# A change to a kernel

A Trainium2 kernel in raw Bass. Each change is traced through the code before it is run; then its result is given, and at the end why.

## The inputs

From the reference program:

~~~python
D_MODEL = 1024
BATCH = 1
SEQ = 256
DEPTH = 2
CHUNK = 64
Q_BLOCK = 128
N_A_LAYERS = DEPTH // 2
N_B_LAYERS = DEPTH - N_A_LAYERS
DIFF_HEAD_DIM = 64
DIFF_V_DIM = 2 * DIFF_HEAD_DIM
DIFF_HEADS = D_MODEL // DIFF_V_DIM
DIFF_WIDTH = DIFF_HEADS * DIFF_V_DIM
MLA_NOPE_DIM = 128
MLA_ROPE_DIM = 64
MLA_V_DIM = 128
MLA_HEADS = D_MODEL // MLA_V_DIM
MLA_Q_RANK = 384
MLA_KV_RANK = 256
ROPE_BASE = 10000.0
N_EXPERTS = 32
N_GROUPS = 8
TOP_K = 2
EXPERT_FF = 256
NORM_EPS = 1e-5
DEEPNORM_ALPHA = (2 * DEPTH) ** 0.25
DEEPNORM_BETA = (8 * DEPTH) ** -0.25
kernel_name = 'hybrid_diffattn_mla_moe_deepnorm'
_drawn_inputs = setup_inputs
def setup_inputs(seed: int = 0) -> dict:
    key = jax.random.key(seed)
    ks = jax.random.split(key, 19)
    d = D_MODEL
    def nrm(k, shape, scale):
        return jax.random.normal(k, shape, dtype=jnp.float32) * scale
    return {
        'x': nrm(ks[0], (BATCH, SEQ, d), 1.0),
        'diff_w_qkv': nrm(ks[1], (N_A_LAYERS, d, 3 * DIFF_WIDTH), d ** -0.5),
        'diff_lambda': nrm(ks[2], (N_A_LAYERS, 4, DIFF_HEAD_DIM), 0.1),
        'diff_subln_g': 1.0 + nrm(ks[3], (N_A_LAYERS, DIFF_V_DIM), 0.01),
        'diff_w_o': nrm(ks[4], (N_A_LAYERS, DIFF_WIDTH, d), DEEPNORM_BETA * DIFF_WIDTH ** -0.5),
        'mla_w_kv_a': nrm(ks[5], (d, MLA_KV_RANK + MLA_ROPE_DIM), d ** -0.5),
        'mla_kv_norm_g': 1.0 + nrm(ks[6], (MLA_KV_RANK,), 0.01),
        'mla_w_kv_b': nrm(ks[7], (MLA_KV_RANK, MLA_HEADS * (MLA_NOPE_DIM + MLA_V_DIM)), MLA_KV_RANK ** -0.5),
        'mla_w_q_a': nrm(ks[8], (N_B_LAYERS, d, MLA_Q_RANK), d ** -0.5),
        'mla_q_norm_g': 1.0 + nrm(ks[9], (N_B_LAYERS, MLA_Q_RANK), 0.01),
        'mla_w_q_b': nrm(ks[10], (N_B_LAYERS, MLA_Q_RANK, MLA_HEADS * (MLA_NOPE_DIM + MLA_ROPE_DIM)), MLA_Q_RANK ** -0.5),
        'mla_w_o': nrm(ks[11], (N_B_LAYERS, MLA_HEADS * MLA_V_DIM, d), DEEPNORM_BETA * (MLA_HEADS * MLA_V_DIM) ** -0.5),
        'router_w': nrm(ks[12], (d, N_EXPERTS), d ** -0.5),
        'router_b': nrm(ks[13], (N_EXPERTS,), 0.01),
        'moe_w_gate': nrm(ks[14], (DEPTH, N_EXPERTS, d, EXPERT_FF), d ** -0.5),
        'moe_w_up': nrm(ks[15], (DEPTH, N_EXPERTS, d, EXPERT_FF), d ** -0.5),
        'moe_w_down': nrm(ks[16], (DEPTH, N_EXPERTS, EXPERT_FF, d), DEEPNORM_BETA * EXPERT_FF ** -0.5),
        'ln_g': 1.0 + nrm(ks[17], (DEPTH, 2, d), 0.01),
        'ln_b': nrm(ks[18], (DEPTH, 2, d), 0.01),
    }
def setup_inputs(seed=0):
    import zlib
    import numpy as np
    out = dict(_drawn_inputs(seed))
    spreads = {}
    factors = {'diff_subln_g': 8.0, 'mla_kv_norm_g': 8.0, 'mla_q_norm_g': 8.0}
    for name, (base, spread) in spreads.items():
        noise = np.random.default_rng([zlib.crc32(name.encode()), seed]).standard_normal(out[name].shape)
        drawn = base * np.exp(spread * noise) if base else spread * noise
        out[name] = jnp.asarray(drawn.astype(out[name].dtype))
    for name, factor in factors.items():
        out[name] = (out[name] * factor).astype(out[name].dtype)
    return out
~~~

## The kernel

This version passes the check below. Parts that the changes do not touch are left out, as marked.

~~~python
import math
from contextlib import ExitStack
import numpy as np
import concourse.bass as bass
from concourse import mybir
F32 = mybir.dt.float32
F32R = mybir.dt.float32r
BF16 = mybir.dt.bfloat16
I32 = mybir.dt.int32
ALU = mybir.AluOpType
ACT = mybir.ActivationFunctionType
AX = mybir.AxisListType
P = 128
SEQ = 256
TT = SEQ // P
D = 1024
KD = D // P
# ... lines 18 to 25 left out
EXPERTS, GROUPS, FF = 32, 8, 256
PER_GROUP = EXPERTS // GROUPS
WIN = 64
PAIRS = EXPERTS // 2
SETS = PAIRS // 2 + 1
SLOTS = 3
KEY = 1024
NSLOT = 2 * SEQ
BLOCKS = NSLOT // WIN
# ... lines 35 to 41 stand in the diff
GATE_PARTS = (2, 5, 8)
LAST_UP_PARTS = (3, 6, 8)
RESIDUAL_PAIRS = (4, 6, 8, 10)
# ... lines 45 to 59 left out
GU = KD * FF
DN = (FF // P) * D
SLOT = 4 * GU + 2 * DN
# ... lines 63 to 69 left out
def swapped(i):
    return i >= 2 and i % 2 == 0
def expert(i, j):
    return 2 * i + (1 - j if swapped(i) else j)
def shape_constants():
# ... lines 75 to 92 left out
    turned = np.array([swapped(i) for i in pairs])
# ... lines 94 to 108 left out
class Phase:
    def __init__(self, sems, totals, layer):
        self.sems, self.totals, self.layer = sems, totals, layer
    def __getitem__(self, name):
        return self.sems[name]
    def __call__(self, name, n):
        return self.sems[name], n + self.layer * self.totals[name]
def build(nc, consts, x, diff_w_qkv, diff_lambda, diff_subln_g, diff_w_o, mla_w_kv_a, mla_kv_norm_g, mla_w_kv_b,
          mla_w_q_a, mla_q_norm_g, mla_w_q_b, mla_w_o, router_w, router_b, moe_w_gate, moe_w_up, moe_w_down,
          ln_g, ln_b, out):
    with ExitStack() as ctx:
# ... lines 120 to 127 left out
        ring, ring_r = zip(*(sb_and_rounded(f"ring{s}", [P, SLOT]) for s in range(SLOTS)))
        xs = sb("x_res", [P, TT, D])
        xT, xT_r = sb_and_rounded("x_T", [P, KD, SEQ])
        work, work_r = sb_and_rounded("work", [P, 8192])
        scratch, scratch_r = sb_and_rounded("scratch", [P, 1920])
# ... lines 133 to 162 left out
        psum = ctx.enter_context(nc.psum_tensor("psum", [P, 8, 512], F32))
# ... lines 164 to 173 left out
        def heads_of(g):
            first = 4 * (g // 6) + 2 * (g % 2)
# ... lines 176 to 220 left out
        sq_junk = work[:, 7808:8192]
        qr_raw = xT[:, 0:4, :].rearrange("p a b -> p (a b)").rearrange("p (t h d) -> p t h d", t=TT, h=HEADS)
        qr_rot = xT[:, 4:8, :].rearrange("p a b -> p (a b)").rearrange("p (t h d) -> p t h d", t=TT, h=HEADS)
        cqT = scratch_r[:, 0:768].rearrange("p (k t) -> p k t", k=QR // P)
        ckvT = scratch_r[:, 768:1280].rearrange("p (k t) -> p k t", k=KVR // P)
# ... lines 226 to 229 left out
        pT = [scratch[:, 768:1152], ring[2][:, 0:384]]
        gb = [a.rearrange("p (s n) -> p s n", s=2) for a in (
# ... lines 232 to 243 stand in the diff
        gate_row = xT[:, 6:8, :]
        diag = scratch[:, 768:1792].rearrange("p (t q n) -> p t q n", t=TT, q=4)
        logit_T = scratch[:, 0:256]
        iota = scratch[:, 256:768]
        comb, comb_b = scratch[:, 0:256], work[:, 7424:7680]
        pick_r, pick_last = work_r[:, 7168:7424], work_r[:, 7424:7680]
        act_s = h_sb = scratch[:, 256:512]
        hT = [scratch[:, a:a + 256].rearrange("p (k c) -> p k c", k=FF // P) for a in (768, 512)]
        window_start = scratch[:, 1792:1792 + EXPERTS]
        g_tmp = scratch[:, 1024:1280]
        y_lo = [work_r[:, 7680:8192], scratch_r[:, 1280:1792]]
        gate_col, gate_col_0, at_col = (small[:, a:a + 1] for a in (16, 17, 18))
        def slot_gu(s, j):
            a = j * 2 * GU
            return ring[s][:, a:a + 2 * GU].rearrange("p (u k f) -> p u k f", u=2, k=KD)
        def slot_pair(s):
            return ring[s][:, 0:4 * GU].rearrange("p (j u k f) -> p j u k f", j=2, u=2, k=KD)
# ... lines 261 to 266 stand in the diff
        x_hi_ready, w_hi_ready, w_lo_ready, w_pool_ready = (
            sem(n) for n in ("x_hi_ready", "w_hi_ready", "w_lo_ready", "w_pool_ready"))
        ld_qkv = [None] + [sem(f"ld_qkv{c}") for c in range(1, 6)]
        ld_qkv0 = [sem(f"ld_qkv0_{q}") for q in range(3)]
        ld_kva, ld_qa, ld_qb, ld_kvb = ld_qkv[1:5]
        ld_gb, x_first, x_second = sem("ld_ln"), sem("x_scaled_first"), sem("x_scaled_second")
        def gb_loaded(l, half=2):
            return ld_gb, 32 * (3 * l + half + 1)
        def scaled(x_sem, l, half=2):
            return x_sem, 3 * l + half + 1
        cast_ready, lam_ready, lam_exp = (sem(n) for n in ("cast_ready", "lam_ready", "lam_exp"))
        totals = {"ps": 4, "sb": KD}
        sems = {n: sem("xt_" + n) for n in totals}
        xt = [Phase(sems, totals, n) for n in range(4)]
# ... lines 281 to 286 left out
        sems = {n: sem(n) for n in totals}
        at = [Phase(sems, totals, l) for l in range(2)]
# ... lines 289 to 294 left out
        sems = {n: sem("ln_" + n) for n in totals}
        ln = [Phase(sems, totals, n) for n in range(4)]
# ... lines 297 to 301 left out
        totals = {"lg_ps": 4, "router_act": 3, "logit": TT + 1, "m_ready": 1, "cnt_sb": 1,
                  "rank_ps": 2, "offs_ready": 1,
                  "pool_prep": 1, "hi_ready": TT, "lo_ps": TT, "lo_ready": TT, "hot_ready": TT, "key_ready": 1, "sort_ps": KD, "sort_act": KD // 2,
                  "sort_dve": KD // 2, "gb_ps": 2, "diag_ready": 4 * TT, "row_ps": TT, "row_sb_a": TT, "row_sb_d": TT,
                  "xg0_ready": 6, "gate_ps": len(GATE_PARTS) + FIRST_JOINT, "xg_ready": 2 * PAIRS - 2, "gu_ps": PAIRS, "s_ready": PAIRS, "h_ready": PAIRS, "ht_ps": PAIRS,
                  "ht_sb": PAIRS, "y0_ps": PAIRS, "y_ps": PAIRS + 1, "y_act": 2 * SETS + 1, "y_dve": 2 * SETS + 1, "g_part": g_parts(PAIRS),
# ... lines 308 to 323 stand in the diff
        out_done = sem("out_done")
        dve_chain, act_chain, pool_chain = sem("dve_chain"), sem("act_chain"), sem("pool_chain")
        def for_pairs_4_up(eng, body):
            with eng.Fori(0, (PAIRS - 4) // (2 * SLOTS)) as it:
                for j in range(2 * SLOTS):
                    body(it * (2 * SLOTS) + (4 + j), 4 + j)
# ... lines 330 to 336 left out
        def overflows(eng, l):
            eng.wait_ge(*mo[l]("offs_ready", 1))
# ... lines 339 to 364 left out
        def _(sp):
# ... lines 366 to 369 left out
            for ld, rows in zip(ld_qkv0, (slice(0, 2), slice(2, 4), slice(4, KD))):
                sp.dma_start(qkv_chunk(ring, 0)[:, rows, :], wq[:, rows, 0:512]).then_inc(ld, 16)
            for c in range(1, 6):
                cols = slice(QKV_COLS[c] * 512, (QKV_COLS[c] + 1) * 512)
                sp.dma_start(qkv_chunk(ring, c), wq[:, :, cols]).then_inc(ld_qkv[c], 16)
                if c == 2:
                    sp.dma_start(cst[:, P:], consts[:, P:CONSTS]).then_inc(ld_cst, 16)
            def load_wo(w, at_):
                sp.dma_start(ring[2][:, at_:at_ + HEADS * D].rearrange("p (h n) -> p h n", h=HEADS),
                             w[0].rearrange("(h p) n -> p h n", p=P)).then_inc(ld_wo, 16)
            sp.wait_ge(qkv_ps, 4)
            load_wo(diff_w_o, wo_a)
# ... lines 382 to 392 stand in the diff
                load_down(l, i, s)
            def load_ln(l):
                for i, w in enumerate((ln_g, ln_b)):
                    sp.dma_start(gb[l][:, i, :], w[l, 1].partition_broadcast(P)).then_inc(ld_gb, 16)
            def moe(l):
                def reload(i, s):
                    sp.wait_ge(*mo[l]("gu_ps", i - 2))
                    load_gate_up(l, i, s)
                    sp.wait_ge(*mo[l]("y_ps", i - 2))
                    load_down(l, i, s)
                def both_experts(w, i):
                    return w[l, 2 * i:2 * i + 2]
                sp.wait_ge(*mo[l]("offs_ready", 1))
# ... lines 406 to 415 stand in the diff
                    sp.dma_start(slot_pair(s)[:, :, 1, ks, :],
                                 both_experts(moe_w_up, i).rearrange("e (p k) f -> p e k f", k=KD)[:, :, ks, :])\
                      .then_inc(rings[l][s]["up"], 16)
                parts = len(GATE_PARTS)
                sp.wait_ge(*mo[l]("gate_ps", parts + 1))
# ... lines 421 to 436 stand in the diff
                sp.wait_ge(*mo[l]("gu_ps", i - 2))
                load_gate_up(l, i, s, (0,))
                for part, ks in enumerate(slice(a, b) for a, b in zip((0,) + LAST_UP_PARTS, LAST_UP_PARTS)):
                    sp.dma_start(slot_pair(s)[:, :, 1, ks, :],
                                 both_experts(moe_w_up, i).rearrange("e (p k) f -> p e k f", k=KD)[:, :, ks, :])\
                      .then_inc((*last_up, rings[l][s]["up"])[part], 16)
                sp.wait_ge(*mo[l]("y_ps", i - 2))
                for c, cols in enumerate(LAST_DOWN_COLS):
                    for j in range(2):
                        sp.dma_start(slot_dn(s, j)[:, :, cols], moe_w_down[l, expert(i, j)]
                                     .rearrange("(p k) n -> p k n", p=P)[:, :, cols])\
                          .then_inc((*last_down, rings[l][s]["dn"])[c], 16)
            def overflow(l, more):
                with sp.If(more):
                    sp.wait_ge(*mo[l]("y_ps", PAIRS + 1))
# ... lines 452 to 461 left out
                    sp.wait_ge(ov[l]["y_ps"], PAIRS * BLOCKS)
# ... lines 463 to 473 left out
            sp.wait_ge(*mo[0]("gu_ps", 14))
            sp.dma_start(qa, mla_w_q_a[0].rearrange("(p k) n -> p k n", k=KD)).then_inc(ld_qa, 16)
            sp.dma_start(kva, mla_w_kv_a.rearrange("(p k) n -> p k n", k=KD)).then_inc(ld_kva, 16)
            sp.wait_ge(*mo[0]("y_ps", 14))
            load_ln(0)
            sp.dma_start(qb, mla_w_q_b[0].rearrange("(k p) n -> p k n", p=P)).then_inc(ld_qb, 16)
            sp.wait_ge(*mo[0]("y_ps", 15))
# ... lines 481 to 484 left out
            sp.wait_ge(*scaled(x_first, 0))
            sp.wait_ge(*scaled(x_second, 0))
# ... lines 487 to 493 left out
            sp.wait_ge(*mo[1]("xg_ready", 2 * PAIRS - 2))
            load_ln(1)
            for c in range(2):
                cols = slice(c * 512, (c + 1) * 512)
                for t, done in ((0, x_second), (1, x_first)):
                    sp.wait_ge(*scaled(done, 1, 2 + c))
# ... lines 500 to 502 left out
        def _(pe):
            def mm(dst, lhsT, rhs, start, stop):
                return pe.matmul(dst, lhsT, rhs, start=start, stop=stop, skip_group_check=True)
# ... lines 506 to 508 left out
            def row_product(l):
                pe.wait_ge(z_ready, TT * l + 1)
                mm(psum[:, ROW_BANK[l], 0:2 * EXPERTS], ones, routing()["rows"], True, True).then_inc(mo[l]["lg_ps"], 1)
# ... lines 512 to 526 left out
            def diff_attention():
# ... lines 528 to 595 left out
                def values(h):
# ... lines 597 to 602 left out
                    bank = psum[:, o_bank(h), 0:SEQ]
# ... lines 604 to 607 left out
                    mm(bank[:, P:SEQ], a[:, 2 * P:3 * P], v[:, 1, hv], False, True).then_inc(s["o_ps"], 1)
# ... lines 609 to 684 left out
            def mla_attention():
# ... lines 686 to 780 left out
                def scores(first):
                    heads = (first, first + 1)
                    if first >= 4:
                        pe.wait_ge(*s("e_ready", 2 * (first - 2)))
# ... lines 785 to 793 left out
                    for h, bank, r in zip(heads, banks, rows):
                        mm(bank[:, P:3 * P], qr[r, h, P:SEQ], krT2[r, :], False, True).then_inc(s["sc_ps"], 1)
# ... lines 796 to 810 left out
                def values(h):
# ... lines 812 to 814 left out
                    bank = psum[:, 4 + h % 2, :]
                    hv = slice(h * P, (h + 1) * P)
                    mm(bank[:, 0:SEQ], v[:, 0, hv], pT[h % 2][:, 0:SEQ], True, False)
                    mm(bank[:, P:SEQ], v[:, 1, hv], pT[h % 2][:, SEQ:3 * P], False, True).then_inc(s["o_ps"], 1)
# ... lines 819 to 848 left out
            def moe(l):
# ... lines 850 to 857 left out
                def parts(t):
# ... lines 859 to 909 left out
                def sort(t, k):
# ... lines 911 to 913 left out
                    if t == TT - 1:
                        last.then_inc(m["sort_ps"], 1)
# ... lines 916 to 924 left out
                    sort(t, KD - 1)
                def rows(t):
# ... lines 927 to 963 stand in the diff
                    return mm(psum[:, 2 * t + c, :], pick[:, t * P:(t + 1) * P], y_lo[c], False, stop)
                def scale_rows(half):
                    pe.wait_ge(*gb_loaded(l, 1))
                    for r, bank in zip((half, 2 + half), GB_BANKS[half]):
                        last = mm(psum[:, bank, :], ones[32 * r:32 * r + 1, :], gb_rows[r], True, True)
                    last.then_inc(m["gb_ps"], 1)
                def combine(n, c):
                    if n == 0:
                        for t in range(TT):
                            pe.wait_ge(*scaled((x_first, x_second)[t], l, c))
                    pe.wait_ge(*m("g_ready", n + 1))
                    pe.wait_ge(*m("y_act", 2 * n + c + 1))
                    pe.wait_ge(*m("y_dve", 2 * n + c + 1))
                    if n == 0:
                        pe.wait_ge(*m("row_sb_a", TT))
                        pe.wait_ge(*m("row_sb_d", TT))
                    for t in range(TT):
# ... lines 981 to 993 stand in the diff
                        pe.wait_ge(*m("h_ready", i + 1))
                        if not first:
                            pe.wait_ge(*m("ht_sb", i))
# ... lines 997 to 1011 stand in the diff
                            for part, (a, b) in enumerate(zip((0,) + LAST_UP_PARTS, LAST_UP_PARTS)):
                                if part < len(last_up):
# ... lines 1014 to 1026 stand in the diff
                            rows(1)
                        elif i == PAIRS - 1:
                            combine(SETS - 2, 0)
                            transpose()
# ... lines 1031 to 1054 stand in the diff
                        for n, cols in enumerate(LAST_DOWN_COLS):
# ... lines 1056 to 1063 stand in the diff
                with pe.If(more_windows):
                    o = ov[l]
                    pe.wait_ge(*m("g_ready", SETS))
                    pe.wait_ge(*m("y_act", 2 * SETS + 1))
                    pe.wait_ge(*m("y_dve", 2 * SETS + 1))
                    pe.sem_inc(o["free"], 1)
# ... lines 1070 to 1077 stand in the diff
                        down_half(0, 0, 0, True, True)
                        down_half(0, 0, 1, True, True).then_inc(o["y_ps"], 1)
                        pe.wait_ge(o["y_act"], n * 2 + 2)
# ... lines 1081 to 1109 left out
        def _(act):
# ... lines 1111 to 1121 left out
            def wo_upper(w, heads):
                for h in heads:
                    act.copy(wo_hi(w, h), wo(ring, w, h)).then_inc(w_hi_ready, 1)
# ... lines 1125 to 1136 left out
            def diff_attention():
                for q in range(4):
                    rows = slice(2 * q, 2 * q + 2)
                    act.wait_ge(*xt[0]("ps", q + 1))
                    act.copy(xT_r[:, rows, :], psum[:, 4 + q, :].rearrange("p (k t) -> p k t", k=2)).then_inc(x_hi_ready, 1)
                    act.wait_ge(ld_qkv0[min(q, 2)], 16)
                    act.copy(w_hi[:, 0, rows, :], qkv_chunk(ring, 0)[:, rows, :]).then_inc(w_hi_ready, 1)
# ... lines 1144 to 1153 left out
                def upper(c, ms):
                    for m in ms:
# ... lines 1156 to 1159 left out
                        act.copy(w_hi[:, c % 2, :, cols], qkv_chunk(ring, c)[:, :, cols]).then_inc(w_hi_ready, 1)
# ... lines 1161 to 1337 left out
            def moe(l):
# ... lines 1339 to 1349 left out
                def upper_part(t):
                    act.wait_ge(*ln[n]("norm", (1, 3)[t]))
                    act.copy(tok_hi[t], xs[:, t, :]).then_inc(m["hi_ready"], 1)
# ... lines 1353 to 1373 left out
                for k in range(0, KD, 2):
                    act.wait_ge(*m("sort_ps", k + 1))
# ... lines 1376 to 1380 left out
                def upper_first(c, ready):
                    act.activation(half(c), psum[:, 4 + c, :], ACT.Copy, scale=gate_col_0).then_inc(ready, 1)
                def upper(n, c, pairs):
                    act.wait_ge(*m(("y0_ps", "y_ps")[c], pairs))
                    act.wait_ge(*m("c_ps", n * 2 + (c - 1)))
                    act.copy(half(c), psum[:, 4 + c, :]).then_inc(m["y_act"], 1)
                def silu(i, first=False):
                    act.wait_ge(*m("gu_ps", i + 1))
                    if not first:
                        act.wait_ge(*m("ht_ps", i))
                    act.activation(act_s, psum[:, 6, 0:FF], ACT.Silu).then_inc(m["s_ready"], 1)
                def transposed(i, b, opening=False):
                    act.wait_ge(*m("ht_ps", i + 1))
                    if not opening:
                        act.wait_ge(*m("y_ps", i - 1))
                    act.copy(hT[b], psum[:, 7, 0:FF].rearrange("p (k c) -> p k c", k=2)).then_inc(m["ht_sb"], 1)
# ... lines 1397 to 1403 left out
                for c in range(2):
                    act.wait_ge(*m(("y0_ps", "y_ps")[c], 1))
# ... lines 1406 to 1423 left out
                act.wait_ge(*m("y0_ps", PAIRS))
                act.wait_ge(*m("c_ps", 2 * (SETS - 1)))
                act.copy(half(0), psum[:, 4, :]).then_inc(m["y_act"], 1)
                for k, cols in enumerate(LAST_DOWN_COLS[1:]):
                    act.wait_ge(*m("y_ps", PAIRS + k))
                    act.copy(y_hi[:, cols], psum[:, LAST_DOWN_BANKS[1 + k], 0:cols.stop - cols.start]).then_inc(m["y_act"], 1)
                with act.If(overflows(act, l)):
                    o = ov[l]
                    def step(i, r, n):
                        act.wait_ge(o["gu"], n + 1)
                        act.activation(act_s, psum[:, 6, 0:FF], ACT.Silu).then_inc(o["s"], 1)
                        act.wait_ge(o["ht_ps"], n + 1)
                        act.copy(hT[0], psum[:, 7, 0:FF].rearrange("p (k c) -> p k c", k=2)).then_inc(o["ht_sb"], 1)
                        act.wait_ge(o["y_ps"], n + 1)
# ... lines 1438 to 1458 left out
        def _(dve):
# ... lines 1460 to 1827 left out
            def moe(l):
# ... lines 1829 to 1914 left out
                def sorted_copy(k):
                    dve.wait_ge(*m("sort_ps", k + 1))
# ... lines 1917 to 1949 left out
                def pick(n):
                    dve.wait_ge(*m("g_part", g_parts(min(2 * n + 1, PAIRS))))
                    dve.tensor_scalar(pick_last if n == SETS - 1 else pick_r, comb, 0.0, None, ALU.is_gt)\
                       .then_inc(m["g_ready"], 1)
                def lower_first(c, ready):
                    dve.scalar_tensor_tensor(out=y_lo[c], in0=psum[:, 4 + c, :], scalar=gate_col_0,
                                             in1=y_hi[:, c * 512:(c + 1) * 512], op0=ALU.mult, op1=ALU.subtract)\
                       .then_inc(ready, 1)
# ... lines 1958 to 1964 left out
                def residual(t, c):
                    cols = slice(c * 512, (c + 1) * 512)
                    dve.wait_ge(*scaled((x_first, x_second)[t], l, c))
                    dve.scalar_tensor_tensor(out=sums[:, t, cols], in0=xs[:, t, cols], scalar=ALPHA,
                                             in1=sums[:, t, cols], op0=ALU.mult, op1=ALU.add)
                def hidden(i):
                    dve.wait_ge(*m("s_ready", i + 1))
                    up = psum[:, 6, FF:2 * FF]
                    if i == 0:
                        dve.tensor_tensor(h_sb, up, act_s, ALU.mult).then_inc(m["h_ready"], 1)
                    else:
                        dve.wait_ge(*m("g_part", g_parts(i + 1)))
                        dve.scalar_tensor_tensor(out=h_sb, in0=up, scalar=gate_col, in1=act_s, op0=ALU.mult,
# ... lines 1978 to 1987 stand in the diff
                    if i > 1:
                        lower(n, 1)
                    weights(i + 1)
                def even_pair(i):
                    n = i // 2
                    hidden(i)
# ... lines 1994 to 2018 left out
                with dve.If(more_windows):
# ... lines 2020 to 2023 left out
                    def step(i, r, n):
                        dve.wait_ge(o["free"], n + 1)
                        dve.wait_ge(o["s"], n + 1)
                        dve.tensor_tensor(h_sb, psum[:, 6, FF:2 * FF], act_s, ALU.mult).then_inc(o["h"], 1)
# ... lines 2028 to 2052 left out
        def _(pool):
            chain = Chain(pool, pool_chain)
            def scale_shift():
# ... lines 2056 to 2059 left out
                pool.tensor_tensor(xs[:, 1, :], xs[:, 1, :], gb[0][:, 1, :], ALU.add).then_inc(x_second, 1)
            def split_wo():
                pool.wait_ge(ld_wo, 32)
                for h in range(4):
# ... lines 2064 to 2077 stand in the diff
                pool.wait_ge(*ln[2 * l]("norm", 1))
                pool.iota(iota, pattern=[[1, NSLOT]], base=0, channel_multiplier=0,
                          allow_small_or_imprecise_dtypes=True).then_inc(m["pool_prep"], 1)
                pool.wait_ge(*m("offs_ready", 1))
                first_starts = [pool.value_load(offs[0:1, j:j + 1], min_val=0, max_val=NSLOT - WIN) for j in range(2)]
                def first_windows(done, ks):
# ... lines 2084 to 2090 stand in the diff
                pool.wait_ge(*m("key_ready", 1))
                pool.wait_ge(*m("sort_ps", KD))
                kg = small[:, 0:8].rearrange("p (q t) -> p q t", q=4)
                for t in range(TT):
                    for q in range(4):
# ... lines 2096 to 2104 stand in the diff
                with pool.If(overflows(pool, l)):
                    pool.wait_ge(*m("gu_ps", PAIRS))
                    def step(i, r, n):
                        pool.wait_ge(ov[l]["free"], n + 1)
                        block_windows(r, ov[l]["xg"])
                    overflow_steps(pool, step)
                    pool.wait_ge(ov[l]["xg"], 2 * PAIRS * BLOCKS)
            def first_tile_out():
                pool.wait_ge(*gb_loaded(1))
                for c in range(2):
                    cols = slice(c * 512, (c + 1) * 512)
                    pool.wait_ge(*ln[3]("sd", TT + c + 1))
                    pool.tensor_tensor(xs[:, 0, cols], xs[:, 0, cols], gb[1][:, 1, cols], ALU.add).then_inc(x_second, 1)
# ... lines 2118 to 2161 left out
            pool.wait_ge(*mo[0]("gu_ps", PAIRS))
# ... lines 2163 to 2178 left out
            pool.wait_ge(*scaled(x_first, 0))
# ... lines 2180 to 2199 left out
~~~

## The check

Each version is built for the chip and then run in the instruction-level simulator with its race detector on. The run must end, and the outputs must be finite and agree with the reference within bounds. A version can fail by a data race, a semaphore race, a deadlock, NaN or inf, wrong values, a read of memory that it has not written, or a refusal by the build. The simulator fills memory that was never written with NaN and refuses most reads of bytes that still belong to an earlier tile.

## Change 1, to the kernel above

~~~diff
--- before.py
+++ after.py
@@ -35,7 +35,7 @@
 BIG = 1e30
 LOADED_TURNS = 4
 FIRST_SPLIT = 5
-FIRST_JOINT = 4
+FIRST_JOINT = 5
 GB_BANKS = ((2, 3), (1, 3))
 LAST_DOWN_COLS = (slice(0, 512), slice(512, 768), slice(768, 1024))
 LAST_DOWN_BANKS = (4, 5, 6)
@@ -232,12 +232,12 @@
             ring[1][:, 10240:SLOT], work[:, 0:2048])]
         XW = NSLOT
         xsT = work[:, 0:KD * XW].rearrange("p (k s) -> p k s", k=KD)
-        xg = work[:, KD * XW:KD * XW + 2 * KD * P].rearrange("p (b k c) -> p b k c", b=2, k=KD)
+        xg = work[:, KD * XW:KD * XW + KD * P].rearrange("p (k c) -> p k c", k=KD)
         top = work[:, KD * XW + 2 * KD * P:KD * XW + 3 * KD * P]
-        gb_rows = [top[32 * r:32 * r + 1, 0:512] for r in range(4)]
+        gb_rows = [work[32 * r:32 * r + 1, 7680:8192] for r in range(4)]
         rw, rw_scaled = (work[:, c:c + KD * EXPERTS].rearrange("p (k e) -> p k e", k=KD) for c in (7680, 7936))
-        tok_hi = [work_r[:, KD * XW:KD * XW + D], xT_r[:, 4:8, :].rearrange("p a b -> p (a b)")]
-        tok_lo = [work_r[:, KD * XW + D:KD * XW + 2 * D], scratch_r[:, 768:1792]]
+        tok_hi = [work_r[:, KD * XW + D:KD * XW + 2 * D], xT_r[:, 4:8, :].rearrange("p a b -> p (a b)")]
+        tok_lo = [work_r[:, KD * XW:KD * XW + D], scratch_r[:, 768:1792]]
         onehot_r = xT_r[:, 0:4, :].rearrange("p a b -> p (a b)").rearrange("p (t s) -> p t s", t=TT)
         y_hi = xT_r[:, 0:4, :].rearrange("p a b -> p (a b)")
         key_row = xT[:, 4:6, :]
@@ -261,6 +261,17 @@
         def slot_dn(s, j):
             a = 4 * GU + j * DN
             return ring[s][:, a:a + DN].rearrange("p (k n) -> p k n", k=FF // P)
+        spare = work[:, KD * XW + D:KD * XW + D + GU]
+        first_gate, first_down = ring[0][:, 0:GU], ring[0][:, 4 * GU:4 * GU + DN]
+        moved_gates = {(3, 0): spare, (4, 0): first_down}
+        def gate_of(i, j):
+            if (i, j) in moved_gates:
+                return moved_gates[i, j].rearrange("p (k f) -> p k f", k=KD)
+            return slot_gu(i % SLOTS, j)[:, 0, :, :]
+        def down_of(i, j):
+            if (i, j) == (3, 0):
+                return first_gate.rearrange("p (k n) -> p k n", k=FF // P)
+            return slot_dn(i % SLOTS, j)
         ld_x, ld_wo, ld_rw = sem("ld_x"), sem("ld_wo"), sem("ld_router")
         SCALES = 6
         ld_ident, ld_cst, ld_scales, ld_small = sem("ld_ident"), sem("ld_cst"), sem("ld_scales"), sem("ld_small")
@@ -308,16 +319,18 @@
                   "g_ready": SETS, "c_ps": 2 * (SETS - 1), "sum_ps": 2 * TT}
         sems = {n: sem("moe_" + n) for n in totals}
         mo = [Phase(sems, totals, l) for l in range(2)]
-        uses = [len(range(s, PAIRS, SLOTS)) for s in range(SLOTS)]
         sems = [{n: sem(f"ring_{n}{s}") for n in ("gate", "up", "dn")} for s in range(SLOTS)]
         last_down = [sem(f"last_down{n}") for n in range(len(LAST_DOWN_COLS) - 1)]
+        ld_moved = dict(zip(("gate3", "down3", "gate4"), ld_qkv0))
         last_up = [sem(f"last_up{n}") for n in range(len(LAST_UP_PARTS) - 1)]
         def gate_loads(i, s):
             parts = len(GATE_PARTS) - 2 if s == 0 and i >= SLOTS else 0
-            return 32 * len(range(s, i + 1, SLOTS)) + 16 * parts
+            return 32 * len(range(s, i + 1, SLOTS)) + 16 * parts - (16 if s == 1 and i >= 4 else 0)
+        def down_loads(i, s):
+            return 32 * len(range(s, i + 1, SLOTS)) - (16 if s == 0 and i >= 3 else 0)
         def up_loads(i, s):
             return 32 * len(range(s, i + 1, SLOTS)) - (16 if i == PAIRS - 1 and i % SLOTS == s else 0)
-        rings = [[Phase(sems[s], {"gate": gate_loads(PAIRS - 1, s), "up": up_loads(PAIRS - 1, s), "dn": 32 * uses[s]}, l)
+        rings = [[Phase(sems[s], {"gate": gate_loads(PAIRS - 1, s), "up": up_loads(PAIRS - 1, s), "dn": down_loads(PAIRS - 1, s)}, l)
                   for s in range(SLOTS)] for l in range(2)]
         names = ("w", "xg", "gu", "s", "h", "ht_ps", "ht_sb", "y_ps", "y_act", "y_dve", "g_part", "g", "free")
         ov = [{n: sem(f"ov_{n}{l}") for n in names} for l in range(2)]
@@ -382,11 +395,12 @@
             def load_gate_up(l, i, s, which=(0, 1), experts=(0, 1)):
                 for u in which:
                     for j in experts:
-                        sp.dma_start(slot_gu(s, j)[:, u, :, :], (moe_w_gate, moe_w_up)[u][l, expert(i, j)]
+                        sp.dma_start(slot_gu(s, j)[:, 1, :, :] if u else gate_of(i, j),
+                                     (moe_w_gate, moe_w_up)[u][l, expert(i, j)]
                                      .rearrange("(p k) f -> p k f", k=KD)).then_inc(rings[l][s][("gate", "up")[u]], 16)
-            def load_down(l, i, s):
-                for j in range(2):
-                    sp.dma_start(slot_dn(s, j), moe_w_down[l, expert(i, j)].rearrange("(p k) n -> p k n", p=P))\
+            def load_down(l, i, s, experts=(0, 1)):
+                for j in experts:
+                    sp.dma_start(down_of(i, j), moe_w_down[l, expert(i, j)].rearrange("(p k) n -> p k n", p=P))\
                       .then_inc(rings[l][s]["dn"], 16)
             def load_pair(l, i, s):
                 load_gate_up(l, i, s)
@@ -406,10 +420,13 @@
                 for r, row in enumerate(gb_rows):
                     w, cols = (ln_g, ln_b)[r // 2], slice(r % 2 * 512, (r % 2 + 1) * 512)
                     sp.dma_start(row, w[l, 0, cols].rearrange("(a n) -> a n", a=1)).then_inc(ld_gb, 16)
+                sp.wait_ge(*mo[l]("sort_ps", KD))
+                sp.dma_start(gate_of(3, 0), moe_w_gate[l, expert(3, 0)].rearrange("(p k) f -> p k f", k=KD))\
+                  .then_inc(ld_moved["gate3"], 16)
                 for part, ks in enumerate(slice(a, b) for a, b in zip((0,) + GATE_PARTS, GATE_PARTS)):
                     sp.wait_ge(*mo[l]("gate_ps", part + 1))
-                    sp.dma_start(slot_pair(0)[:, :, 0, ks, :],
-                                 both_experts(moe_w_gate, 3).rearrange("e (p k) f -> p e k f", k=KD)[:, :, ks, :])\
+                    sp.dma_start(gate_of(3, 1)[:, ks, :],
+                                 moe_w_gate[l, expert(3, 1)].rearrange("(p k) f -> p k f", k=KD)[:, ks, :])\
                       .then_inc(rings[l][0]["gate"], 16)
                 def load_half_up(i, s, half):
                     ks = slice(half * KD // 2, (half + 1) * KD // 2)
@@ -421,16 +438,26 @@
                 load_half_up(3, 0, 0)
                 sp.wait_ge(*mo[l]("gu_ps", 1))
                 load_half_up(3, 0, 1)
+                sp.dma_start(down_of(3, 0), moe_w_down[l, expert(3, 0)].rearrange("(p k) n -> p k n", p=P))\
+                  .then_inc(ld_moved["down3"], 16)
                 sp.wait_ge(*mo[l]("y_ps", 1))
-                load_down(l, 3, 0)
+                load_down(l, 3, 0, (1,))
+                sp.dma_start(gate_of(4, 0), moe_w_gate[l, expert(4, 0)].rearrange("(p k) f -> p k f", k=KD))\
+                  .then_inc(ld_moved["gate4"], 16)
                 for i in range(SLOTS + 1, SLOTS + FIRST_JOINT):
                     s = i % SLOTS
                     sp.wait_ge(*mo[l]("gate_ps", parts + i - SLOTS + 1))
-                    load_gate_up(l, i, s, (0,))
+                    load_gate_up(l, i, s, (0,), (1,) if i in (4, 6) else (0, 1))
                     sp.wait_ge(*mo[l]("gu_ps", i - 2))
                     load_gate_up(l, i, s, (1,))
                     sp.wait_ge(*mo[l]("y_ps", i - 2))
-                    load_down(l, i, s)
+                    if i == 6:
+                        load_gate_up(l, i, s, (0,), (0,))
+                        load_down(l, i, s, (1,))
+                        sp.wait_ge(*mo[l]("gate_ps", parts + 4 + 1))
+                        load_down(l, i, s, (0,))
+                    else:
+                        load_down(l, i, s)
                 for i in range(SLOTS + FIRST_JOINT, PAIRS - 1):
                     reload(i, i % SLOTS)
                 i, s = PAIRS - 1, (PAIRS - 1) % SLOTS
@@ -927,37 +954,38 @@
                     pe.wait_ge(*m("diag_ready", 4 * (t + 1)))
                     mm(psum[:, t, :], ones, diag[:, t, :, :].rearrange("p q n -> p (q n)"), True, True)\
                       .then_inc(m["row_ps"], 1)
-                def gate_or_up(u, s, buf, ks=range(KD)):
+                def gate_or_up(u, i, ks=range(KD)):
                     for k in ks:
                         for j in range(2):
                             last = mm(psum[j * WIN:(j + 1) * WIN, 6, u * FF:(u + 1) * FF],
-                                      xg[:, buf, k, j * WIN:(j + 1) * WIN], slot_gu(s, j)[:, u, k, :],
+                                      xg[:, k, j * WIN:(j + 1) * WIN],
+                                      (slot_gu(i % SLOTS, j)[:, 1, :, :] if u else gate_of(i, j))[:, k, :],
                                       k == 0, k == KD - 1)
                     return last
-                def gate_and_up(s, buf):
+                def gate_and_up(s):
                     for k in range(KD):
                         for j in range(2):
-                            last = mm(psum[j * WIN:(j + 1) * WIN, 6, :], xg[:, buf, k, j * WIN:(j + 1) * WIN],
+                            last = mm(psum[j * WIN:(j + 1) * WIN, 6, :], xg[:, k, j * WIN:(j + 1) * WIN],
                                       slot_gu(s, j)[:, :, k, :], k == 0, k == KD - 1)
                     return last
                 def transpose_h():
                     for k in range(FF // P):
                         last = pe.transpose(psum[:, 7, k * P:(k + 1) * P], h_sb[:, k::FF // P], ident)
                     return last
-                def down_cols(s, b, cols, bank, opens, closes):
+                def down_cols(i, b, cols, bank, opens, closes):
                     for k in range(FF // P):
                         for j in range(2):
                             last = mm(psum[j * WIN:(j + 1) * WIN, bank, 0:cols.stop - cols.start],
-                                      hT[b][:, k, j * WIN:(j + 1) * WIN], slot_dn(s, j)[:, k, cols], opens and k == 0,
+                                      hT[b][:, k, j * WIN:(j + 1) * WIN], down_of(i, j)[:, k, cols], opens and k == 0,
                                       closes and k == FF // P - 1)
                     return last
-                def down_half(s, b, c, opens, closes):
-                    return down_cols(s, b, slice(c * 512, (c + 1) * 512), 4 + c, opens, closes)
+                def down_half(i, b, c, opens, closes):
+                    return down_cols(i, b, slice(c * 512, (c + 1) * 512), 4 + c, opens, closes)
                 def down(i, c):
                     if i % 2 == 1:
                         pe.wait_ge(*m("y_act", i + c))
                         pe.wait_ge(*m("y_dve", i + c))
-                    down_half(i % SLOTS, i % 2, c, i % 2 == 1 or i == 0, i % 2 == 0 or i == PAIRS - 1)\
+                    down_half(i, i % 2, c, i % 2 == 1 or i == 0, i % 2 == 0 or i == PAIRS - 1)\
                         .then_inc(m[("y0_ps", "y_ps")[c]], 1)
                 def add_rows(t, c, pick, start=False, stop=False):
                     mm(psum[:, 2 * t + c, :], pick[:, t * P:(t + 1) * P], y_hi[:, c * 512:(c + 1) * 512], start, False)
@@ -981,13 +1009,14 @@
                         last = add_rows(t, c, pick_r, n == 0)
                     last.then_inc(m["c_ps"], 1)
                 def pair(i, waits_for_up=True):
-                    s, buf, first = i % SLOTS, (i + 1) % 2, i == 0
-                    turn = i // SLOTS + 1
+                    s, first = i % SLOTS, i == 0
                     if first:
                         pe.wait_ge(*m("xg0_ready", 2))
                     else:
                         pe.wait_ge(*m("xg_ready", i * 2))
                     pe.wait_ge(*rings[l][s]("gate", gate_loads(i, s)))
+                    if i in (3, 4):
+                        pe.wait_ge(ld_moved[f"gate{i}"], 16 * (l + 2))
                     if not first:
                         pe.wait_ge(*m("h_ready", i))
                     def transpose():
@@ -997,15 +1026,15 @@
                         transpose_h().then_inc(m["ht_ps"], 1)
                     if waits_for_up:
                         if first:
-                            gate_or_up(0, s, buf, range(2)).then_inc(m["gate_ps"], 1)
-                            gate_or_up(0, s, buf, range(2, 4))
+                            gate_or_up(0, i, range(2)).then_inc(m["gate_ps"], 1)
+                            gate_or_up(0, i, range(2, 4))
                             pe.wait_ge(*m("xg0_ready", 4))
-                            gate_or_up(0, s, buf, range(4, 5)).then_inc(m["gate_ps"], 1)
-                            gate_or_up(0, s, buf, range(5, 6))
+                            gate_or_up(0, i, range(4, 5)).then_inc(m["gate_ps"], 1)
+                            gate_or_up(0, i, range(5, 6))
                             pe.wait_ge(*m("xg0_ready", 6))
-                            gate_or_up(0, s, buf, range(6, KD)).then_inc(m["gate_ps"], 1)
+                            gate_or_up(0, i, range(6, KD)).then_inc(m["gate_ps"], 1)
                         else:
-                            last = gate_or_up(0, s, buf)
+                            last = gate_or_up(0, i)
                             if i < FIRST_JOINT:
                                 last.then_inc(m["gate_ps"], 1)
                         if i == PAIRS - 1:
@@ -1014,13 +1043,13 @@
                                     pe.wait_ge(last_up[part], 16 * (l + 1))
                                 else:
                                     pe.wait_ge(*rings[l][s]("up", up_loads(i, s)))
-                                last = gate_or_up(1, s, buf, range(a, b))
+                                last = gate_or_up(1, i, range(a, b))
                             last.then_inc(m["gu_ps"], 1)
                         else:
                             pe.wait_ge(*rings[l][s]("up", up_loads(i, s)))
                             if first:
-                                gate_or_up(1, s, buf, range(KD // 2)).then_inc(m["gate_ps"], 1)
-                            gate_or_up(1, s, buf, range(KD // 2 if first else 0, KD)).then_inc(m["gu_ps"], 1)
+                                gate_or_up(1, i, range(KD // 2)).then_inc(m["gate_ps"], 1)
+                            gate_or_up(1, i, range(KD // 2 if first else 0, KD)).then_inc(m["gu_ps"], 1)
                         if first:
                             rows(0)
                             transpose()
@@ -1031,24 +1060,31 @@
                             combine(SETS - 2, 1)
                     else:
                         pe.wait_ge(*rings[l][s]("up", up_loads(i, s)))
-                        gate_and_up(s, buf).then_inc(m["gu_ps"], 1)
-                    if 1 <= i <= FIRST_SPLIT:
+                        gate_and_up(s).then_inc(m["gu_ps"], 1)
+                    if i == 1:
+                        for t in range(TT):
+                            pe.wait_ge(*scaled((x_first, x_second)[t], l, 0))
+                        scale_rows(1)
+                        transpose()
+                    elif 1 < i <= FIRST_SPLIT:
                         combine((i - 1) // 2, 1 - i % 2)
                         transpose()
-                        if i == 1:
-                            scale_rows(1)
                     elif FIRST_SPLIT < i < PAIRS - 1:
                         down(i - 1, 1)
                         transpose()
                         combine((i - 1) // 2, 1 - i % 2)
                     pe.wait_ge(*m("ht_sb", i + 1))
                     if i < PAIRS - 1:
-                        pe.wait_ge(*rings[l][s]("dn", turn * 32))
+                        pe.wait_ge(*rings[l][s]("dn", down_loads(i, s)))
+                        if i == 3:
+                            pe.wait_ge(ld_moved["down3"], 16 * (l + 2))
                         down(i, 0)
                         if i < FIRST_SPLIT or i == PAIRS - 2:
                             down(i, 1)
                         if first:
                             scale_rows(0)
+                        elif i == 1:
+                            combine(0, 0)
                     else:
                         pe.wait_ge(*m("y_act", i + 1))
                         pe.wait_ge(*m("y_dve", i + 1))
@@ -1056,8 +1092,8 @@
                             if n < len(last_down):
                                 pe.wait_ge(last_down[n], 32 * (l + 1))
                             else:
-                                pe.wait_ge(*rings[l][s]("dn", turn * 32))
-                            down_cols(s, i % 2, cols, LAST_DOWN_BANKS[n], True, True).then_inc(m["y_ps" if n else "y0_ps"], 1)
+                                pe.wait_ge(*rings[l][s]("dn", down_loads(i, s)))
+                            down_cols(i, i % 2, cols, LAST_DOWN_BANKS[n], True, True).then_inc(m["y_ps" if n else "y0_ps"], 1)
                 more_windows = overflows(pe, l)
                 for i in range(PAIRS):
                     pair(i, i < FIRST_JOINT or i > LOADED_TURNS * SLOTS)
@@ -1070,8 +1106,8 @@
                     def step(i, r, n):
                         pe.wait_ge(o["w"], n * 96 + 96)
                         pe.wait_ge(o["xg"], n * 2 + 2)
-                        gate_or_up(0, 0, 0)
-                        gate_or_up(1, 0, 0).then_inc(o["gu"], 1)
+                        gate_or_up(0, 0)
+                        gate_or_up(1, 0).then_inc(o["gu"], 1)
                         pe.wait_ge(o["h"], n + 1)
                         transpose_h().then_inc(o["ht_ps"], 1)
                         pe.wait_ge(o["ht_sb"], n + 1)
@@ -1978,10 +2014,14 @@
                                                  op1=ALU.mult).then_inc(m["h_ready"], 1)
                 def odd_pair(i):
                     n = i // 2
+                    if i == 1:
+                        hidden(i)
+                        dve.wait_ge(*m("gb_ps", 2))
                     lower(n, 0)
                     if i in (1, PAIRS - 1):
                         lower(n, 1)
-                    hidden(i)
+                    if i > 1:
+                        hidden(i)
                     if i == PAIRS - 1:
                         pick(SETS - 1)
                         return
@@ -2064,14 +2104,14 @@
                     chain(pool.tensor_copy(wo_hi(wo_b, h), wo(ring, wo_b, h)))
                     pool.tensor_tensor(wo(ring_r, wo_b, h), wo(ring, wo_b, h), wo_hi(wo_b, h), ALU.subtract)\
                         .then_inc(w_pool_ready, 1)
-            def windows(i, turned, buf, ready):
+            def windows(i, turned, ready):
                 for j in range(2):
                     a = pool.value_load(offs[0:1, bass.ds(i * 2 + (1 - j if turned else j), 1)], min_val=0,
                                         max_val=NSLOT - WIN)
-                    pool.tensor_copy(xg[:, buf, :, j * WIN:(j + 1) * WIN], xsT[:, :, bass.ds(a, WIN)]).then_inc(ready, 1)
+                    pool.tensor_copy(xg[:, :, j * WIN:(j + 1) * WIN], xsT[:, :, bass.ds(a, WIN)]).then_inc(ready, 1)
             def block_windows(r, ready):
                 for j in range(2):
-                    pool.tensor_copy(xg[:, 0, :, j * WIN:(j + 1) * WIN], xsT[:, :, bass.ds(r * WIN, WIN)])\
+                    pool.tensor_copy(xg[:, :, j * WIN:(j + 1) * WIN], xsT[:, :, bass.ds(r * WIN, WIN)])\
                         .then_inc(ready, 1)
             def moe(l):
                 m = mo[l]
@@ -2084,7 +2124,7 @@
                     pool.wait_ge(*m("sort_act", done))
                     pool.wait_ge(*m("sort_dve", done))
                     for j, a in enumerate(first_starts):
-                        pool.tensor_copy(xg[:, 1, ks, j * WIN:(j + 1) * WIN], xsT[:, ks, bass.ds(a, WIN)])\
+                        pool.tensor_copy(xg[:, ks, j * WIN:(j + 1) * WIN], xsT[:, ks, bass.ds(a, WIN)])\
                             .then_inc(m["xg0_ready"], 1)
                 for done, ks in ((2, slice(0, 4)), (3, slice(4, 6)), (4, slice(6, KD))):
                     first_windows(done, ks)
@@ -2096,9 +2136,10 @@
                         pool.tensor_scalar(diag[:, t, q, :], ident, kg[:, q, t:t + 1], None, ALU.mult)\
                             .then_inc(m["diag_ready"], 1)
                 def pair(i, n):
-                    pool.wait_ge(*m("gu_ps", i - 1))
-                    windows(i, swapped(n), (n + 1) % 2, m["xg_ready"])
-                windows(1, False, 0, m["xg_ready"])
+                    pool.wait_ge(*m("gu_ps", i))
+                    windows(i, swapped(n), m["xg_ready"])
+                pool.wait_ge(*m("gu_ps", 1))
+                windows(1, False, m["xg_ready"])
                 pair(2, 2)
                 pair(3, 3)
                 for_pairs_4_up(pool, pair)
~~~

### Trace

1. Hunks in order.
- FIRST_JOINT 4→5: pair 4 also runs gate and up separately; the `gate_ps` total becomes 3+5=8.
- xg becomes one buffer, work[4096:5120]. gb_rows move to work[7680:8192]; tok_hi[0] and tok_lo[0] swap, to 5120:6144 and 4096:5120.
- spare is work[5120:7168]. gate(3,0) goes to spare, gate(4,0) to ring0[4GU:4GU+DN], down(3,0) to ring0[0:GU].
- Semaphores: ld_moved reuses ld_qkv0; gate_loads changes and down_loads is new.
- SP: moved loads, new waits at pair 6.
- PE: new signatures, moved-load waits, scale_rows(1) and combine(0,0) change places.
- DVE: hidden(1) before lower, with a wait on gb_ps 2.
- Pool: windows wait on `gu_ps` i instead of i-1.

2. Sizes. GU = 8·256 = 2048 and DN = 2·1024 = 2048, so each moved block fits its new home exactly. spare ends at 7168, where pick_r begins. No allocation grows.

3. `gate_ps` count. Pair 0 gives three gate parts plus one in the up half, making 4. Pairs 1 to 4 (`i < FIRST_JOINT`) give one each, so pair i leaves 4+i and the total is 8. SP at i=4 waits for 3+4-3+1=5 (pair 1), i=5 for 6, i=6 for 7 (pair 3), i=7 for 8 (pair 4). Each names the previous user of that slot.

4. Gate and down counts.
- Slot 0 gate: pair 0 gives 32 and pair 3 three parts of 16, together 80. gate_loads(3,0)=64+16=80. Pair 6 adds 32: 112=96+16.
- Slot 1: pair 1 gives 32, pair 4 gives 16; gate_loads(4,1)=64-16=48. Pair 7: 80=96-16.
- Slot 0 down: 32, then 16; down_loads(3,0)=48. Pair 6 gives 80=96-16.
- Pair 15: two column groups go to last_down and the third adds 32 to slot 0, as the formula counts. Layer totals use the same functions.

5. ld_moved: can a stale increment meet the wait? Each ld_qkv0 semaphore received 16 once, in diff attention. `pe.wait_ge(ld_moved[f"gate{i}"], 16 * (l + 2))` asks 32, then 48. One load per layer on each semaphore makes the value exact. The early ACT wait for 16 precedes the MoE through its data, and layer 1's increment follows layer 0's wait. It holds.

6. ring0 lifetimes.
- down(3,0) at ring0[0:GU] is issued after gate_ps 3 and gu_ps 1, so pair 0's gate is read out.
- gate(4,0) at the old down area is issued after `sp.wait_ge(*mo[l]("y_ps", 1))`; that increment is on down(0,1), and PE matmuls complete in order, so both halves are read.
- Pair 6: gate(6,0) overwrites down(3,0) after y_ps 4, which is down(3,1). down(6,0) overwrites gate(4,0) after gate_ps 8, which is pair 4's last gate matmul.
- Could SP stick at gate_ps 8? Pair 4's loads were issued at i=4 and before, and pair 5's at i=5, so PE can reach it.

7. Expert order. expert(4,0)=9 since pair 4 is swapped; both loads and both uses index with the same (i,j). Pair 3 is not swapped, so `both_experts` for its up still matches gate_of(3,1).

8. spare overlays tok_hi[0]. Its DMA waits for sort_ps KD, incremented on the last tile's sort for each k, so no sort matmul is left to read it. `top` at 6144:7168 also lies under spare; whether unseen lines still use it then is left out. The old gb_rows were already DMAed into its first half after offs_ready.

9. xg overlays tok_lo[0]. first_windows with done=2 writes xg k 0..3, work[4096:4608], after sort_act 2 and sort_dve 2, which stand for sorts k 0..3. Those read tok columns 0..511 if sort slices by k (body left out). In the old layout buffer 1 covered tok_lo[0] at 5120:6144 in the same columns, and the swap keeps that relation.

10. Single xg buffer. windows(1) waits gu_ps 1, on pair 0's last up matmul; windows(i) waits gu_ps i, on pair i-1's last read. PE pair i waits xg_ready 2i. Pair 15 waits 30 = 2·16-2. Pool needs nothing from PE's later pair before writing, so no cycle. `block_windows` starts after gu_ps PAIRS and `free`.

11. gb_rows under rw and y_lo[0]. The DMA follows offs_ready, by which the router products that read rw are consumed. y_lo[0] is first written by lower(0,0). The new `dve.wait_ge(*m("gb_ps", 2))` comes after both scale_rows have read the rows; without it this would be a race.

12. Does that wait close a cycle? gb_ps 2 needs scale_rows(1), which on PE needs pair 1's gate and up, then scaled half 0. gb_ps 1 is sent at the end of pair 0. The scaling lines are left out, but the old PE also waited for scaled half 0 before transpose(1), and the old DVE ran hidden(1) in odd_pair(1), so that scaling cannot stand behind hidden(1). Now hidden(1) needs s_ready 2, whose silu needs gu_ps 2 and ht_ps 1, both sent before scale_rows(1). PE's transpose(1) needs h_ready 2, which now no longer follows lower. down(1,0) needs y_dve 1, and lower(0,0) runs once gb_ps 2 arrives. No cycle.

13. combine(0,0) after down(1,1). It writes banks 0 and 2; down wrote 4 and 5. Its y_hi and y_lo[0] are overwritten only later: upper(1,0) waits c_ps ≥ 1 and y0_ps for set 1. combine(0,1) still runs in pair 2 after it, so c_ps keeps its order.

14. Is bank 1 free for scale_rows(1), with GB_BANKS[1]=(1,3)? rows(1) wrote bank 1, and ACT and DVE copy it out under row_sb_a and row_sb_d. Formerly combine(0,0) waited for both at TT before scale_rows(1); now only the scaled waits stand there. Bank 3 is closed by scaled half 0, whose operation reads it. For bank 1 the order must come through DVE: the scaling needs two tensor inputs with one in PSUM, so it is VectorE work. If it follows DVE's own row copy and weights(0), which needs both copied rows to make gate_col_0, the order is carried. gb_ps 1 comes late on PE, after down(0,1), and weights(0) is wanted before that by upper_first. The deciding lines (1397 to 1403, 1994 to 2018) are left out, so this stays open with the likelier reading safe.

15. Correction to the scope of step 14: the Trainium skill's PSUM page makes any two engines on one bank and quadrant a collision, so the ACT copy matters as much as the DVE one. weights reading both key_row and gate_row implies a DVE wait on row_sb_a, which covers ACT too.

16. Overflow and leftovers. `gate_or_up(0, 0)` and `down_half(0, 0, ...)` resolve to slot 0, because (0,j) is not moved. `turn` and `uses` vanish; every printed use is replaced. Operands stay F32 in SBUF, with gb_rows at partitions 0, 32, 64 and 96 matching `ones`.

17. Weighing. Counts, lifetimes and waits agree on the printed lines. The riskiest new access is scale_rows(1) into bank 1, closed only through the scaled half 0 wait and DVE's order; next is y_lo[0] over gb_rows, closed by the gb_ps 2 wait. The forecast is a pass; if it fails, a race on bank 1 is the likeliest way.

Verdict before the run: it passes the check (chance of passing: 72 in 100).

### Result

The version passed the check. It also gave the right result on a Trainium2 chip.

## Why change 1 passed

A near version failed with a semaphore race:

~~~text
SemaphoreRace: SP (I-100) increments semaphore 213:ring_gate0 from 32 to 48 and is not ordered after PE (I-1467)'s wait for it >= 32, which can be met by SP (I-74) (incremented it to 16), SP (I-75) (incremented it to 32) and also by SP (I-75) (incremented it to 32) and this update: on hardware the wait may pass after either.
~~~

From that version to this one (the hunks that bear on the fault; 2 others are left out):

~~~diff
--- before.py
+++ after.py
@@ -320,14 +320,16 @@
         sems = {n: sem("moe_" + n) for n in totals}
         mo = [Phase(sems, totals, l) for l in range(2)]
-        uses = [len(range(s, PAIRS, SLOTS)) for s in range(SLOTS)]
         sems = [{n: sem(f"ring_{n}{s}") for n in ("gate", "up", "dn")} for s in range(SLOTS)]
         last_down = [sem(f"last_down{n}") for n in range(len(LAST_DOWN_COLS) - 1)]
+        ld_moved = dict(zip(("gate3", "down3", "gate4"), ld_qkv0))
         last_up = [sem(f"last_up{n}") for n in range(len(LAST_UP_PARTS) - 1)]
         def gate_loads(i, s):
-            parts = len(GATE_PARTS) - 1 if s == 0 and i >= SLOTS else 0
-            return 32 * len(range(s, i + 1, SLOTS)) + 16 * parts
+            parts = len(GATE_PARTS) - 2 if s == 0 and i >= SLOTS else 0
+            return 32 * len(range(s, i + 1, SLOTS)) + 16 * parts - (16 if s == 1 and i >= 4 else 0)
+        def down_loads(i, s):
+            return 32 * len(range(s, i + 1, SLOTS)) - (16 if s == 0 and i >= 3 else 0)
         def up_loads(i, s):
             return 32 * len(range(s, i + 1, SLOTS)) - (16 if i == PAIRS - 1 and i % SLOTS == s else 0)
-        rings = [[Phase(sems[s], {"gate": gate_loads(PAIRS - 1, s), "up": up_loads(PAIRS - 1, s), "dn": 32 * uses[s]}, l)
+        rings = [[Phase(sems[s], {"gate": gate_loads(PAIRS - 1, s), "up": up_loads(PAIRS - 1, s), "dn": down_loads(PAIRS - 1, s)}, l)
                   for s in range(SLOTS)] for l in range(2)]
         names = ("w", "xg", "gu", "s", "h", "ht_ps", "ht_sb", "y_ps", "y_act", "y_dve", "g_part", "g", "free")
@@ -420,5 +422,6 @@
                     sp.dma_start(row, w[l, 0, cols].rearrange("(a n) -> a n", a=1)).then_inc(ld_gb, 16)
                 sp.wait_ge(*mo[l]("sort_ps", KD))
-                load_gate_up(l, 3, 0, (0,), (0,))
+                sp.dma_start(gate_of(3, 0), moe_w_gate[l, expert(3, 0)].rearrange("(p k) f -> p k f", k=KD))\
+                  .then_inc(ld_moved["gate3"], 16)
                 for part, ks in enumerate(slice(a, b) for a, b in zip((0,) + GATE_PARTS, GATE_PARTS)):
                     sp.wait_ge(*mo[l]("gate_ps", part + 1))
@@ -436,8 +439,10 @@
                 sp.wait_ge(*mo[l]("gu_ps", 1))
                 load_half_up(3, 0, 1)
-                load_down(l, 3, 0, (0,))
+                sp.dma_start(down_of(3, 0), moe_w_down[l, expert(3, 0)].rearrange("(p k) n -> p k n", p=P))\
+                  .then_inc(ld_moved["down3"], 16)
                 sp.wait_ge(*mo[l]("y_ps", 1))
                 load_down(l, 3, 0, (1,))
-                load_gate_up(l, 4, 1, (0,), (0,))
+                sp.dma_start(gate_of(4, 0), moe_w_gate[l, expert(4, 0)].rearrange("(p k) f -> p k f", k=KD))\
+                  .then_inc(ld_moved["gate4"], 16)
                 for i in range(SLOTS + 1, SLOTS + FIRST_JOINT):
                     s = i % SLOTS
@@ -1012,4 +1016,6 @@
                         pe.wait_ge(*m("xg_ready", i * 2))
                     pe.wait_ge(*rings[l][s]("gate", gate_loads(i, s)))
+                    if i in (3, 4):
+                        pe.wait_ge(ld_moved[f"gate{i}"], 16 * (l + 2))
                     if not first:
                         pe.wait_ge(*m("h_ready", i))
@@ -1070,5 +1076,7 @@
                     pe.wait_ge(*m("ht_sb", i + 1))
                     if i < PAIRS - 1:
-                        pe.wait_ge(*rings[l][s]("dn", turn * 32))
+                        pe.wait_ge(*rings[l][s]("dn", down_loads(i, s)))
+                        if i == 3:
+                            pe.wait_ge(ld_moved["down3"], 16 * (l + 2))
                         down(i, 0)
                         if i < FIRST_SPLIT or i == PAIRS - 2:
~~~

The place most easily broken is the early load of pair 3's first gate block. SP issues it after only `sp.wait_ge(*mo[l]("sort_ps", KD))`, and sort_ps does not show that PE has passed pair 0's wait for ring_gate0 >= 32.

The near version issued it as `load_gate_up(l, 3, 0, (0,), (0,))`, counting on ring_gate0. The message names that increment, 32 to 48, as unordered after PE's wait. The skill's DMA page gives the reason: engine completions of a later DMA can fill the count while an earlier one has not fully landed, so pair 0 could have read an unfinished gate.

Here `.then_inc(ld_moved["gate3"], 16)` puts the load on a semaphore that no ring load uses (one of ld_qkv0, reused), and pair 3 waits for it at `16 * (l + 2)`. The next ring_gate0 increments follow `sp.wait_ge(*mo[l]("gate_ps", part + 1))`; gate_ps 1 comes from matmuls behind pair 0's wait.

The down3 load (after gu_ps 1, before PE's dn wait of 32) and the gate4 load (after y_ps 1, before pair 1's gate wait of 32) likely had the same fault; the message does not name them. The counts without the moved loads agree: 80, 112 on gate slot 0; 48, 80 on gate slot 1; 48, 80 on down slot 0.

The trace in hindsight. Steps 4 and 5 decided it: the counts and the exact values 32 and 48 on the reused semaphores recount correctly. Neither asked why the moved loads must leave the ring semaphores, which is the near version's fault, so the central risk was only partly closed.

Step 12 is false in "so that scaling cannot stand behind hidden(1)": before the change hidden(1) needed gu_ps 2, which PE sent before combine(0, 0) waited for the scaling, so the old order would have allowed the scaling after hidden(1). Scaling placed after lower(0, 0) would now close a cycle through gb_ps 2; only the left-out DVE lines, and the pass, rule that out. Step 14 passes over `pe.wait_ge(*gb_loaded(l, 1))` inside scale_rows, which does not order bank 1.

Steps 8, 9, 11, 12, 14 and 15 rested on left-out lines or inference. The pass settles, for the simulator's checks, the bank 1 doubt and the doubt over `top` under spare. The chip run showed a right result, which does not itself prove the order.

To carry over. When a DMA is issued earlier than before, check that its increment is ordered, for every earlier wait on the same semaphore, after the wait or after the increments that the wait counts, not merely that the totals agree; otherwise cure it, for example with a wait before the DMA that gives this order or with another semaphore.
